# A change to a kernel

A Trainium2 kernel in raw Bass. Each change is traced through the code before it is run; then its result is given, and at the end why.

## The inputs

From the reference program:

~~~python
D_MODEL = 1024
BATCH = 1
SEQ = 256
DEPTH = 2
HEAD_DIM = 64
A_HEADS = 8
A_KV = 2
B_HEADS = 8
B_KV = 2
C_HEADS = 16
D_FF = 2816
GRID_W = 64
Q_BLOCK = 128
WINDOW = 128
NA_KH = 8
NA_KW = 16
ROPE_THETA = 10000.0
EPS = 1e-6
EVEN_IN = (A_HEADS + 2 * A_KV + B_HEADS + 2 * B_KV) * HEAD_DIM
EVEN_OUT = (A_HEADS + B_HEADS) * HEAD_DIM
ODD_IN = 3 * C_HEADS * HEAD_DIM
ODD_OUT = C_HEADS * HEAD_DIM
NEG_INF = -1e30
DEPTH_2 = 1
N_META = 16
BLK = 128
META_BLK = BLK
MLA_HEADS = 6
MLA_Q_RANK = 256
MLA_KV_RANK = 128
MLA_NOPE = 64
MLA_ROPE = 32
MLA_V = 64
DIFF_HEADS = 4
DIFF_QK = 32
DIFF_V = 2 * DIFF_QK
SWA_HEADS = 6
SWA_KV_HEADS = 2
SWA_HD = 64
REL_BUCKETS = 32
REL_MAX_DIST = 128
N_BIAS_HEADS = DIFF_HEADS + SWA_HEADS
D_FF_2 = -(-(8 * D_MODEL) // (3 * 256)) * 256
NEG_INF_2 = -1e30
D_IN = sum(IN_WIDTHS)
IN_OFFSETS = tuple(sum(IN_WIDTHS[:i + 1]) for i in range(len(IN_WIDTHS) - 1))
D_MIX = MLA_HEADS * MLA_V + DIFF_HEADS * DIFF_V + SWA_HEADS * SWA_HD
def setup_inputs(seed=0):
    out = dict(first_inputs(seed))
    for name, value in second_inputs(seed + 1).items():
        if name != "x":
            out[name + "_2"] = value
    return out
def setup_inputs(seed=0):
    import zlib
    import numpy as np
    out = dict(_drawn_inputs(seed))
    spreads = {}
    factors = {'a_q_norm': 5.744,
     'a_k_norm': 6.304,
     'b_sink': 8.0,
     'c_rel_bias': 2.761,
     'attn_norm_2': 3.943,
     'mla_q_norm_2': 8.0,
     'mla_kv_norm_2': 8.0,
     'diff_lambda_2': 64.0,
     'diff_subln_2': 39.177,
     'swa_sinks_2': 43.236,
     'ffn_norm_2': 4.041,
     'final_norm_2': 8.119}
    for name, (base, spread) in spreads.items():
        noise = np.random.default_rng([zlib.crc32(name.encode()), seed]).standard_normal(out[name].shape)
        drawn = base * np.exp(spread * noise) if base else spread * noise
        out[name] = __import__('jax').numpy.asarray(drawn.astype(out[name].dtype))
    for name, factor in factors.items():
        out[name] = (out[name] * factor).astype(out[name].dtype)
    return out
~~~

## The kernel

This version passes the check below. Parts that the changes do not touch are left out, as marked.

~~~python
import math
from contextlib import ExitStack
import numpy as np
import concourse.bass as bass
from concourse import mybir
F32 = mybir.dt.float32
F32R = mybir.dt.float32r
ACT = mybir.ActivationFunctionType
ALU = mybir.AluOpType
AX = mybir.AxisListType
P = 128
D = 1024
SEQ = 256
TT = SEQ // P
KT = D // P
FF = 2816
FT = FF // P
RING = 6
# ... lines 19 to 24 stand in the diff
KH, KW = 8, 16
META = 16
KEYS2 = SEQ + META
KEY_AT = (0, P + META)
META_AT = P
SEEN = (P + META, KEYS2)
NEG = -1e30
THETA = 10000.0
# ... lines 33 to 41 left out
ODD_GROUPS = [(c, 512) for c in range(2 * D, ODD_IN, 512)]
PAIRS = 8
# ... lines 44 to 57 left out
MROWS = 64
# ... lines 59 to 108 left out
def constants():
    parts = constant_parts()
# ... lines 111 to 120 left out
STEPS = [("ffn", 3 * FT), ("even", 12), ("out", KT), ("ffn", 3 * FT), ("ffn", 3 * FT), ("odd", 24),
         ("out", KT), ("ffn", 3 * FT), ("second", IN2_BLOCKS), ("out", KT), ("ffn", 3 * FT)]
FIRST = [sum(n for _, n in STEPS[:i]) for i in range(len(STEPS))]
BLOCKS = sum(n for _, n in STEPS)
# ... lines 125 to 149 left out
        at = [h in z for z in SWA_PAIRS].index(True)
# ... lines 151 to 157 left out
EVEN_U, ODD_U, SECOND_U = make_units()
# ... lines 159 to 164 left out
PAIR_NO, BANK_NO = {}, {}
# ... lines 166 to 198 left out
def build(nc, a, out):
    ctx = ExitStack()
    with ctx:
        def sb(name, shape, dt=F32):
            return ctx.enter_context(nc.sbuf_tensor("sb_" + name, shape, dt))
        def sem(name):
            return ctx.enter_context(nc.semaphore(name))
        w_raw = sb("w_raw", [P, RING, BLK])
        w_hi = sb("w_hi", [P, RING, BLK], F32R)
        w_lo = sb("w_lo", [P, RING, BLK], F32R)
# ... lines 209 to 221 left out
        small = sb("small", [P, 640])
# ... lines 223 to 232 left out
        gain_last = qt[:, 0:4, :].rearrange("p a c -> p (a c)")
# ... lines 234 to 240 left out
        gu = ctx.enter_context(nc.psum_tensor("gu", [P, 2, 2, 512], F32))
# ... lines 242 to 254 left out
        xn = flat[:, 3584:3584 + TT * D].rearrange("p (t c) -> p t c", t=TT)
# ... lines 256 to 266 left out
        inner_sq = flat[:, 0:2048].rearrange("p (b c) -> p b c", b=4)
# ... lines 268 to 291 left out
            return x[:, 2 * b:2 * b + 2, :].rearrange("p k c -> p (k c)")
        meta_x, meta_xn = mwork[:, 0:D], mwork[:, D:2 * D]
        sq_sum, mean_sq, rstd = small[:, 0:24], small[:, 24:48], small[:, 48:72]
        hsum, hmean, hrstd = small[:, 72:104], small[:, 104:136], small[:, 136:168]
        neg_max, p_sum, e_sink, p_rcp = (
            small[:, c:c + TT * N_PB].rearrange("p (b t) -> p b t", b=N_PB) for c in range(460, 460 + 4 * TT * N_PB, TT * N_PB))
        sinks, neg_sinks = small[:, 184:198], small[:, 200:214]
# ... lines 299 to 305 stand in the diff
        q_gain_col, q_gain_swap = small[:, 448:449], small[:, 449:450]
        cq_gain_col, ckv_gain_col = small[:, 456:458], small[:, 458:459]
        r_square, r_scale = small[:, 452:454], small[:, 454:456]
        k_gain, sub_gain = head_gain[:, 0:HD], head_gain[:, HD:2 * HD]
        loaded = [sem(f"loaded{i}") for i in range(RING)]
        gain_rows_loaded, gain_turned, gain_ready = sem("gain_rows_loaded"), sem("gain_turned"), sem("gain_ready")
        gains_loaded, ones_set = sem("gains_loaded"), sem("ones_set")
        bias_loaded = [sem(f"bias_loaded{i}") for i in range(N_BT)]
        x_loaded, consts_loaded, stored, dist_stored = sem("x_loaded"), sem("consts_loaded"), sem("stored"), sem("dist_stored")
        hi_done, lo_done, block_used = sem("hi_done"), sem("lo_done"), sem("block_used")
        squares, pool_step, rstd_ready, xn_ready = sem("squares"), sem("pool_step"), sem("rstd_ready"), sem("xn_ready")
        x_turned, h_hi, h_split, x_updated = sem("x_turned"), sem("h_hi"), sem("h_split"), sem("x_updated")
# ... lines 318 to 323 stand in the diff
        k_turned, k_copied, chunk_ready = sem("k_turned"), sem("k_copied"), sem("chunk_ready")
        latent_scaled, rot_copied, diff_scaled, diff_turned = sem("latent_scaled"), sem("rot_copied"), sem("diff_scaled"), sem("diff_turned")
        rot_half, w_qb_loaded = sem("rot_half"), sem("w_qb_loaded")
        meta_squares, meta_rstd, meta_xn_ready, meta_turned = sem("meta_squares"), sem("meta_rstd"), sem("meta_xn_ready"), sem("meta_turned")
        meta_hi, meta_split, out_squares, out_rstd = sem("meta_hi"), sem("meta_split"), sem("out_squares"), sem("out_rstd")
        half_copied, gu_summed, tanh_done, gated_ready = sem("half_copied"), sem("gu_summed"), sem("tanh_done"), sem("gated_ready")
        hidden_ready, hidden_hi, hidden_split = sem("hidden_ready"), sem("hidden_hi"), sem("hidden_split")
        y_first, dve_step, y_bank = sem("y_first"), sem("dve_step"), sem("y_bank")
        proj_ready, head_sums, head_rstd, prep_done = sem("proj_ready"), sem("head_sums"), sem("head_rstd"), sem("prep_done")
        meta_ready, job_done, job_copied = sem("meta_ready"), sem("job_done"), sem("job_copied")
        meta_exchanged, tile_out = sem("meta_exchanged"), sem("tile_out")
        scores_ready, max_ready, exp_ready = sem("scores_ready"), sem("max_ready"), sem("exp_ready")
        probs_ready, probs_turned, probs_t_ready = sem("probs_ready"), sem("probs_turned"), sem("probs_t_ready")
        pv_done, out_hi, out_split = sem("pv_done"), sem("out_hi"), sem("out_split")
        last_gain_loaded = sem("last_gain_loaded")
        q_table_loaded, even_row_made, even_row_copied = sem("q_table_loaded"), sem("even_row_made"), sem("even_row_copied")
        raw_copied, swapped, q_half, q_ready = sem("raw_copied"), sem("swapped"), sem("q_half"), sem("q_ready")
        keys_squared = sem("keys_squared")
        qk_ready, odd_row_made, odd_row_copied = sem("qk_ready"), sem("odd_row_made"), sem("odd_row_copied")
        near_gathered, near_loaded, near_masked, near_stored = sem("near_gathered"), sem("near_loaded"), sem("near_masked"), sem("near_stored")
        lam_sums, lam_exp, dist_done, dist_ready = sem("lam_sums"), sem("lam_exp"), sem("dist_done"), sem("dist_ready")
        tables_ready, diff_hi, diff_split = sem("tables_ready"), sem("diff_hi"), sem("diff_split")
        row_made, row_copied, scaled = sem("row_made"), sem("row_copied"), sem("scaled")
        expanded, ident_loaded = sem("expanded"), sem("ident_loaded")
        diff_copied, latent_made = sem("diff_copied"), sem("latent_made")
        latent_copied, latent_loaded = sem("latent_copied"), sem("latent_loaded")
# ... lines 350 to 388 left out
        def _(sp):
            def load(n, slot, src, width):
                if not isinstance(n, int) or n >= RING:
                    sp.wait_ge(lo_done, n - RING + 1)
                dst = w_raw[:, slot, 0:width[0] * width[1]].rearrange("p (k c) -> p k c", k=width[0])
                sp.dma_start(dst, src).then_inc(loaded[slot], 16)
# ... lines 395 to 422 left out
            for t in range(TT):
                sp.dma_start(x_rows[:, t, :], a["x"][0, t * P:(t + 1) * P, :]).then_inc(x_loaded, 16)
            for step in PLAN:
                if step[0] == "ffn":
                    ffn_loads(FIRST[step[1]], *FFN_W[step[2]])
                if step[0] == "mix":
# ... lines 429 to 439 left out
                    if step[2] == "second":
# ... lines 441 to 452 left out
                        for h0, h1 in SWA_PAIRS:
                            if h1 - h0 == 1:
                                load(n, n % RING, w_in_v[:, :, IN2_SQ + HD * h0:IN2_SQ + HD * h0 + P], (KT, P))
                            else:
                                sp.wait_ge(lo_done, n - RING + 1)
                                dst = w_raw[:, n % RING, :].rearrange("p (k c) -> p k c", k=KT)
                                for i, h in enumerate((h0, h1)):
                                    c0 = IN2_SQ + HD * h
                                    sp.dma_start(dst[:, :, HD * i:HD * i + HD], w_in_v[:, :, c0:c0 + HD]).then_inc(loaded[n % RING], 16)
# ... lines 462 to 466 left out
                    if step[2] == "odd":
                        for pair in range(PAIRS):
                            for c0 in (pair * P, D + pair * P):
                                load(n, n % RING, w_in_v[:, :, c0:c0 + P], (KT, P))
                                n += 1
                    for k in OUT_ORDER[step[2]]:
                        load(n, n % RING, w_out[k * P:(k + 1) * P, :].rearrange("p (k c) -> p k c", k=1), (1, D))
                        n += 1
# ... lines 475 to 481 stand in the diff
        def _(pool):
            steps = [0]
            def chain(ins):
                steps[0] += 1
                ins.then_inc(pool_step, 1)
                pool.wait_ge(pool_step, steps[0])
            def sum_inner_squares():
                acc = sq_acc[:, 1, :]
                pool.wait_ge(inner_squares, 2)
                chain(nc.gpsimd.tensor_tensor(acc, inner_sq[:, 0, :], inner_sq[:, 1, :], ALU.add))
                pool.wait_ge(inner_squares, 3)
                chain(nc.gpsimd.tensor_tensor(acc, acc, inner_sq[:, 2, :], ALU.add))
                pool.wait_ge(inner_squares, 4)
                chain(nc.gpsimd.tensor_tensor(acc, acc, inner_sq[:, 3, :], ALU.add))
                nc.gpsimd.tensor_tensor(acc[:, 0:SEQ], acc[:, 0:SEQ], acc[:, SEQ:2 * SEQ], ALU.add).then_inc(inner_added, 1)
            def power(dst, src, rows=P):
                return nc.gpsimd.tensor_tensor(dst, src, minus_half[0:rows, :].broadcast_to([rows, src.shape[1]]), ALU.pow)
            def norm_rstd(j):
                i, c = INDEX[j], RSTD_COL[j]
                if j == 0:
                    pool.wait_ge(row_squares, TT)
                    chain(nc.gpsimd.tensor_scalar(mean_sq[:, c:c + TT], sq_sum[:, c:c + TT], 1.0 / D, EPS, ALU.mult, ALU.add))
                    power(rstd[:, c:c + TT], mean_sq[:, c:c + TT]).then_inc(rstd_ready, 1)
# ... lines 505 to 518 left out
                power(rstd[:, c:c + TT], mean_sq[:, c:c + TT]).then_inc(rstd_ready, 1)
            def rows_rstd(done, count, rows, c, sem_out):
                pool.wait_ge(done, count)
                chain(nc.gpsimd.tensor_scalar(mean_sq[0:rows, c:c + 1], sq_sum[0:rows, c:c + 1], 1.0 / D, EPS, ALU.mult, ALU.add))
                power(rstd[0:rows, c:c + 1], mean_sq[0:rows, c:c + 1], rows).then_inc(sem_out, 1)
            def head_norm(count, c0, c1, width, rows=P):
                pool.wait_ge(head_sums, count)
# ... lines 526 to 566 left out
            def axial_keys():
# ... lines 568 to 571 left out
                parts = lambda z: z.rearrange("p (h a c) -> p h a c", h=2, a=2)
# ... lines 573 to 607 left out
            def near_table():
# ... lines 609 to 615 left out
                for g in range(2):
# ... lines 617 to 624 left out
                    for r in range(0, 4 * n_rows, 2):
                        nc.gpsimd.tensor_tensor(rows[:, r:r + 2], rows[:, r:r + 2], mask, ALU.add).then_inc(near_masked, 1)
# ... lines 627 to 633 left out
            def load_constants():
# ... lines 635 to 652 left out
                pool.dma_start(gain_meta, a["attn_norm_2"][0][None, :].broadcast_to([META, D])).then_inc(consts_loaded, 16)
# ... lines 654 to 714 left out
                    head_norm(6, 0, 2, 256)
                    head_norm(7, 2, 4, 128)
                    head_norm(8, 4, 5, 128, MROWS)
                    scale_latents()
                    turn_key_rows()
                    load_biases(BIASES["second"][0] + N_BT + 3, N_BIAS - N_BT - 3)
                    head_norm(9, 8, 16, HD)
# ... lines 722 to 729 stand in the diff
            def split_hi(n, slot, loads, w=BLK, first=False):
                act.wait_ge(loaded[slot], 16 * loads)
                if not first:
                    act.wait_ge(block_used, n - RING + 1)
                nc.scalar.activation(w_hi[:, slot, 0:w], w_raw[:, slot, 0:w], ACT.Copy).then_inc(hi_done, 1)
            def split_any(n):
                if n < BLOCKS:
                    split_hi(n, n % RING, loads_of(n), WIDTH_OF[n], n < RING)
            def norm(j):
                i, g = INDEX[j], GAIN_COL[j]
                if j == 0:
                    c = RSTD_COL[0]
                    def squares_of(t):
                        nc.scalar.activation(xn[:, t, :], x_rows[:, t, :], ACT.Square, accum_out=sq_sum[:, c + t:c + t + 1]).then_inc(row_squares, 1)
                    def gained(b):
                        act.wait_ge(x_turned, b + 1)
                        for e in range(2):
                            k = 2 * b + e
                            nc.scalar.activation(act_t[:, k, 0:SEQ], y[:, b, e * SEQ:(e + 1) * SEQ], ACT.Copy, scale=gain_t[:, g + k:g + k + 1]).then_inc(h_hi, 1)
# ... lines 749 to 764 left out
                for b in range(4):
                    act.wait_ge(x_updated, 4 * i + b + 1)
                    for k in (2 * b, 2 * b + 1):
                        nc.scalar.activation(act_t[:, k, 0:SEQ], x[:, k, :], ACT.Copy, scale=gain_t[:, g + k:g + k + 1]).then_inc(h_hi, 1)
                    nc.scalar.activation(x_sq[:, b, :], x_bank(b), ACT.Square).then_inc(squares, 1)
                if j == 7:
                    g6 = GAIN_COL[INNER]
                    for b in range(4):
                        for c, k in enumerate((2 * b, 2 * b + 1)):
                            ins = nc.scalar.activation(inner_sq[:, b, c * SEQ:(c + 1) * SEQ], x[:, k, :], ACT.Square, scale=gain_t[:, g6 + k:g6 + k + 1])
                        ins.then_inc(inner_squares, 1)
            def meta_square():
                act.wait_ge(consts_loaded, 16 * N_CONSTS)
                c = RSTD_COL[META_NORM]
                nc.scalar.activation(meta_xn[0:META, :], meta_x[0:META, :], ACT.Square, accum_out=sq_sum[0:META, c:c + 1]).then_inc(meta_squares, 1)
            def meta_to_hi():
                act.wait_ge(meta_turned, 1)
                src = y[:, 2, 0:KT * META].rearrange("p (k c) -> p k c", k=KT)
                for d in range(2):
                    ins = nc.scalar.activation(meta_v[:, :, d, d, :], src, ACT.Copy)
                ins.then_inc(meta_hi, 1)
            def final_norm():
                c = RSTD_COL[FINAL]
                act.wait_ge(y_first, 1)
                nc.scalar.activation(xn[:, 0, :], y[:, 0:2, :].rearrange("p h c -> p (h c)"), ACT.Square,
# ... lines 790 to 802 stand in the diff
            def tanh(tile, b):
                act.wait_ge(scaled, tile * 2 + 1)
                nc.scalar.activation(tanhs[:, b, :], sums[:, b, 0, :], ACT.Tanh, scale=0.5).then_inc(tanh_done, 1)
            def hidden_to_hi(tile, n_free, b, h=None):
                act.wait_ge(hidden_ready, tile + 1)
                if n_free is not None:
                    act.wait_ge(block_used, n_free + 1)
                nc.scalar.activation(hid_t[:, b if h is None else h, 0, :], hidden[:, b, :], ACT.Copy).then_inc(hidden_hi, 1)
            def ffn(n0, tile0):
# ... lines 812 to 815 left out
                nc.scalar.activation(rstd_row, y[:, 0, 0:SEQ], ACT.Copy).then_inc(row_copied, 1)
# ... lines 817 to 855 left out
            def exp(un):
# ... lines 857 to 859 left out
                if plain:
                    act.wait_ge(head_rstd, 2 + un.out[0])
                    scales = query_scale(un)
                    for t in range(TT):
                        ins = nc.scalar.activation(prob[:, b, t, 0:SEQ], gu[:, un.u % 2, 0, t * SEQ:(t + 1) * SEQ], ACT.Exp,
                                                   scale=scales[:, t:t + 1], bias=neg_max[:, b, t:t + 1], accum_out=p_sum[:, b, t:t + 1])
                    ins.then_inc(exp_ready, 1)
                    return
                for t in range(TT):
                    w = width_of(un, t)
                    ins = nc.scalar.activation(prob[:, b, t, 0:w], prob[:, b, t, 0:w], ACT.Exp,
                                               bias=neg_max[:, b, t:t + 1], accum_out=p_sum[:, b, t:t + 1])
# ... lines 872 to 874 left out
            def copy_probs(un):
# ... lines 876 to 882 left out
                ins = nc.scalar.activation(prob_t[:, un.t % 2, 0:w], y[:, turn_bank(un), 0:w], ACT.Copy)
                if un.diff:
                    ins = nc.scalar.activation(prob_t[0:META, un.t % 2, 2 * SEQ:], y[0:META, 1 - turn_bank(un), 0:SEQ], ACT.Copy)
                ins.then_inc(probs_t_ready, 1)
            def finish_unit(un):
                if un.diff:
                    act.wait_ge(pv_done, un.t + 1)
                    h = un.diff[0]
                    dst = work[:, :, S_DO + HD * h:S_DO + HD * h + HD]
                    nc.scalar.activation(dst, y[:, 2 + out_bank(un), 0:P].rearrange("p (t c) -> p t c", t=TT), ACT.Copy).then_inc(diff_copied, 1)
                elif un.u in PAIR_NO:
                    act.wait_ge(pv_done, un.t + 1)
# ... lines 895 to 904 stand in the diff
                    if j >= 0:
                        copy_probs(ODD_U[2 * j])
                        copy_probs(ODD_U[2 * j + 1])
                    if -1 <= j < PAIRS - 1:
                        exp(ODD_U[2 * j + 2])
                        exp(ODD_U[2 * j + 3])
                    if j < PAIRS - 2:
                        split_any(n + 1)
                        n += 2
                finish_unit(ODD_U[-1])
                return n
            def latent_copy(step):
                act.wait_ge(latent_made, step + 1)
                bank = gu[:, latent_bank(step), 1, :]
                if step == 0:
                    for k in range(2):
                        ins = nc.scalar.activation(q_latent[:, k * SEQ:(k + 1) * SEQ], bank[:, k * SEQ:(k + 1) * SEQ], ACT.Copy,
                                                   scale=cq_gain_col[:, k:k + 1])
                elif step == 1:
                    ins = nc.scalar.activation(kv_latent, bank[:, 0:KEYS2], ACT.Copy, scale=ckv_gain_col)
                elif step == 2:
                    ins = nc.scalar.activation(kt[:, 6, :], bank[:, 0:KEYS2], ACT.Copy)
# ... lines 927 to 940 left out
            def second_mix(n0):
# ... lines 942 to 948 left out
                act.wait_ge(block_used, n0 + 4)
# ... lines 950 to 957 left out
                nc.scalar.activation(row6, y[:, 0, SEQ:2 * SEQ], ACT.Copy).then_inc(rows_copied, 1)
                split(5)
                for c in range(2):
                    act.wait_ge(k_turned, c + 1)
                    nc.scalar.activation(kt[:, c, :], y[:, 2 + c, 0:KEYS2], ACT.Copy).then_inc(k_copied, 1)
# ... lines 963 to 966 left out
                for j, pair in enumerate(SECOND_PAIRS):
# ... lines 968 to 971 left out
                    if j == 1:
                        act.wait_ge(block_used, n0 + 10)
# ... lines 974 to 976 left out
                        nc.scalar.activation(wcol(1, S_CQ, 416), gu[:, 1, 1, 0:416], ACT.Copy, scale=over_rms[1]).then_inc(tile_out, 1)
                        act.wait_ge(meta_ready, 3)
                        nc.scalar.activation(wcol(0, S_CQ, 416), gu[:, 0, 1, 0:416], ACT.Copy, scale=over_rms[0]).then_inc(proj_ready, 1)
                    if j == 2:
                        act.wait_ge(block_used, n0 + 12)
# ... lines 982 to 985 left out
                    if j == 3:
                        act.wait_ge(k_turned, 3)
                        nc.scalar.activation(kt[:, 2, :], gu[:, 1, 1, 0:KEYS2], ACT.Copy).then_inc(k_copied, 1)
# ... lines 989 to 998 left out
                    if j == 6:
                        for i in range(2):
                            act.wait_ge(diff_turned, i + 1)
                            nc.scalar.activation(out_pair("second", 3 + i)[:, 0:SEQ], y[:, diff_bank(i), 0:SEQ], ACT.Copy).then_inc(diff_hi, 1)
# ... lines 1003 to 1005 left out
                    if j == 1:
# ... lines 1007 to 1012 left out
                        nc.scalar.activation(mwork[0:MROWS, M_SQ:M_SQ + P], mwork[0:MROWS, M_CKV:M_CKV + P], ACT.Square,
                                             accum_out=hsum[0:MROWS, 4:5]).then_inc(head_sums, 1)
# ... lines 1015 to 1022 left out
            def even_mix(n0):
# ... lines 1024 to 1029 left out
                act.wait_ge(block_used, n0 + 2)
# ... lines 1031 to 1034 left out
                nc.scalar.activation(row6, y[:, 0, 0:SEQ], ACT.Copy).then_inc(even_row_copied, 1)
# ... lines 1036 to 1039 left out
                act.wait_ge(block_used, n0 + 4)
# ... lines 1041 to 1043 left out
                def raw(c):
                    act.wait_ge(block_used, n0 + 4 + c + 1)
# ... lines 1046 to 1053 left out
                def keys(i):
# ... lines 1055 to 1057 left out
                    nc.scalar.activation(kt[:, at:at + 2, 0:SEQ], key_bank(i).rearrange("p (a c) -> p a c", a=2), ACT.Copy).then_inc(job_copied, 1)
# ... lines 1059 to 1086 left out
            def mix(kind, n0):
# ... lines 1088 to 1097 left out
                for j, (c0, w) in enumerate(groups):
# ... lines 1099 to 1103 left out
                    act.wait_ge(block_used, n0 + 4 * j + 4)
# ... lines 1105 to 1108 left out
                    if kind == "odd" and j == 0:
                        act.wait_ge(odd_row_made, 1)
                        nc.scalar.activation(row6, y[:, 0, 0:SEQ], ACT.Copy).then_inc(odd_row_copied, 1)
# ... lines 1112 to 1137 left out
        def _(dve):
            steps = [0]
            def chain(ins):
                steps[0] += 1
                ins.then_inc(dve_step, 1)
                dve.wait_ge(dve_step, steps[0])
# ... lines 1144 to 1147 left out
            def split_any(n):
                if n < BLOCKS:
                    split_lo(n, n % RING, WIDTH_OF[n])
# ... lines 1151 to 1159 left out
            def to_x(version, b, scale):
# ... lines 1161 to 1163 left out
                else:
                    if b < 3:
                        dve.wait_ge(y_bank, 3 * (version - 1) + b + 1)
                    else:
                        dve.wait_ge(block_used, BLOCKS_BEFORE[version])
# ... lines 1169 to 1204 left out
            def add_squares(j):
# ... lines 1206 to 1212 left out
                nc.vector.tensor_tensor(acc[:, 0:SEQ], acc[:, 0:SEQ], acc[:, SEQ:2 * SEQ], ALU.add).then_inc(sums_added, 1)
            def mean_of(j):
# ... lines 1215 to 1220 left out
                else:
                    ins = nc.vector.tensor_scalar(mean_sq[:, c:c + TT], y[:, 0, 0:TT], 1.0 / D, EPS, ALU.mult, ALU.add)
# ... lines 1223 to 1230 left out
            def meta_norm():
                dve.wait_ge(meta_rstd, 1)
                c = RSTD_COL[META_NORM]
                nc.vector.scalar_tensor_tensor(out=meta_xn[0:META, :], in0=meta_x[0:META, :], scalar=rstd[0:META, c:c + 1],
# ... lines 1235 to 1237 left out
                src = y[:, 2, 0:KT * META].rearrange("p (k c) -> p k c", k=KT)
                for d in range(2):
                    ins = nc.vector.tensor_tensor(meta_v[:, :, d, 1 - d, :], src, meta_v[:, :, d, d, :].bitcast(F32), ALU.subtract)
                ins.then_inc(meta_split, 1)
            def final_norm():
                dve.wait_ge(last_gain_loaded, 16)
                c = RSTD_COL[FINAL]
# ... lines 1245 to 1257 stand in the diff
            def over_rms_of(tile, b, w):
                dve.wait_ge(gu_summed, tile * 2 + (w + 1))
                nc.vector.tensor_tensor(sums[:, b, w, :], sums[:, b, w, :], rstd_row, ALU.mult).then_inc(scaled, 1)
            def gate(tile, b):
                dve.wait_ge(tanh_done, tile + 1)
                nc.vector.scalar_tensor_tensor(out=gated[:, b, :], in0=tanhs[:, b, :], scalar=1.0, in1=sums[:, b, 0, :],
                                               op0=ALU.add, op1=ALU.mult).then_inc(gated_ready, 1)
# ... lines 1265 to 1331 left out
            def head_sums_of(c0, n, s0):
                sums_v = hsum[:, s0:s0 + TT * n].rearrange("p (t h) -> p t h", t=TT)
                nc.vector.tensor_reduce(sums_v, heads_of(c0, n), AX.X, ALU.add).then_inc(head_sums, 1)
# ... lines 1335 to 1340 left out
            def even_groups(n0):
# ... lines 1342 to 1351 left out
                def turn_query(c):
# ... lines 1353 to 1361 left out
                    nc.vector.tensor_tensor(qt[:, (c + 4) % 8, :], work[:, 0, E_Q1:E_Q1 + SEQ], work[:, 0, E_Q2:E_Q2 + SEQ],
                                            ALU.add).then_inc(q_ready, 1)
# ... lines 1364 to 1407 left out
            def chunk_out(c, n0):
                dve.wait_ge(block_used, n0 + CHUNK_BLOCK[c] + 1)
                nc.vector.scalar_tensor_tensor(out=qt[:, c, :], in0=gu[:, CHUNK_BANK[c], 1, 0:SEQ], scalar=(DQK if c < 2 else HD) ** -0.5,
                                               in1=row7, op0=ALU.mult, op1=ALU.mult).then_inc(chunk_ready, 1)
            def turn_rot(i):
# ... lines 1413 to 1418 left out
                nc.vector.tensor_tensor(qt[0:rows, 8 + i, :], tmp[:, 0:SEQ], tmp[:, SEQ:], ALU.add).then_inc(rot_copied, 1)
# ... lines 1420 to 1426 left out
            def second_mix(n0):
                def split(m):
                    split_any(n0 + AHEAD + m)
                def add_metas(i):
                    parts = [[(1, M_DK, 512, y[:, 1, :])], [(2, M_CKV + 96, 64, gu[:, 1, 1, 416:480]), (3, M_CKV, 96, gu[:, 0, 1, 416:512])],
                             [(4, M_SK, 256, gu[:, 0, 1, 0:256])]][i]
                    for done, c0, w, src in parts:
                        dve.wait_ge(meta_exchanged, done)
                        z = mwork[0:MROWS, c0:c0 + w]
                        nc.vector.tensor_tensor(z, src[0:MROWS, :], z, ALU.add).then_inc(meta_ready, 1)
# ... lines 1437 to 1527 left out
            def normalise(un):
# ... lines 1529 to 1536 left out
                if un.diff and un.diff[1]:
                    chain(nc.vector.tensor_scalar(p_rcp[:, b, :], p_rcp[:, b, :], lam, None, ALU.mult))
                    for t in range(TT):
                        w = width_of(un, t)
                        ins = nc.vector.scalar_tensor_tensor(out=prob[:, b, t, 0:w], in0=prob[:, b, t, 0:w], scalar=p_rcp[:, b, t:t + 1],
                                                             in1=prob[:, (b - 1) % N_PB, t, 0:w], op0=ALU.mult, op1=ALU.add)
# ... lines 1543 to 1550 left out
            def pair_lo(un):
                dve.wait_ge(out_hi, PAIR_NO[un.u] + 1)
                dst = out_of(un)
                nc.vector.tensor_tensor(dst[:, SEQ:], y[:, 2 + out_bank(un), 0:SEQ], dst[:, 0:SEQ].bitcast(F32),
                                        ALU.subtract).then_inc(out_split, 1)
            def to_heads(c, n0):
                dve.wait_ge(block_used, n0 + 9 + c)
                dst = (qt if c % 2 == 0 else kt)[:, c // 2, 0:SEQ]
                nc.vector.scalar_tensor_tensor(out=dst, in0=gu[:, c % 2, 1, 0:SEQ], scalar=HD ** -0.5 if c % 2 == 0 else 1.0,
                                               in1=row6, op0=ALU.mult, op1=ALU.mult).then_inc(qk_ready, 1)
# ... lines 1561 to 1571 stand in the diff
                        for un in ODD_U[2 * j + 2:2 * j + 4]:
                            normalise(un)
                    if j == PAIRS - 2:
                        split_any(n)
                        n += 1
                    if j < PAIRS - 2:
                        to_heads(2 * j + 5, n0)
                        split_any(n + 1)
                        n += 2
                pair_lo(ODD_U[-1])
                return n
            diff_out = work[:, :, S_DO:S_DO + DIFF_H * HD].rearrange("p t (h c) -> p t h c", c=HD)
            def diff_sums():
# ... lines 1585 to 1589 left out
                nc.vector.tensor_reduce(hsum[:, 8:16].rearrange("p (t h) -> p t h", t=TT), tmp, AX.X, ALU.add).then_inc(head_sums, 1)
# ... lines 1591 to 1605 left out
            def sinks_lambda_distances():
# ... lines 1607 to 1610 left out
                nc.vector.tensor_reduce(lam_s, lam_prod.rearrange("p (a c) -> p a c", a=2), AX.X, ALU.add).then_inc(lam_sums, 1)
# ... lines 1612 to 1642 left out
            scale = 1.0
            for step in PLAN:
# ... lines 1645 to 1663 left out
                if step[0] == "ffn":
                    ffn(FIRST[step[1]], FT * step[2])
                    scale = 0.5
                if step[0] == "mix":
                    mix(step[2], FIRST[step[1]])
                    scale = 1.0
            final_norm()
        @block.tensor
        def _(pe):
# ... lines 1673 to 1699 left out
            def first_tile(n, j):
                i = INDEX[j]
                for k in range(KT):
                    pe.wait_ge(h_split, 8 * i + k + 1)
                    for w in range(2):
# ... lines 1705 to 1707 left out
                        cols = slice(k * P, (k + 1) * P)
                        parts = [(w_hi, 2 * SEQ), (w_lo, SEQ)]
# ... lines 1710 to 1714 left out
                        if k == KT - 1:
                            ins.then_inc(block_used, 1)
            def opening_tile():
# ... lines 1718 to 1722 left out
                def low(w, ks):
# ... lines 1724 to 1726 left out
                    if k == KT - 1:
                        ins.then_inc(block_used, 1)
# ... lines 1729 to 1735 left out
            def gate_up(n, slot, tile, b, between=None, at=0):
                for w in range(2):
# ... lines 1738 to 1741 left out
                    for k in range(KT):
                        if between and (w, k) == (at, KT - 2):
                            between()
                        cols = slice(k * P, (k + 1) * P)
                        parts = [(w_hi, 2 * SEQ), (w_lo, SEQ)]
# ... lines 1747 to 1751 left out
                    ins.then_inc(block_used, 1)
            def cols_block(n, slot, rhs_hi, rhs_lo, first):
                s = slot % RING
                pe.wait_ge(lo_done, n + 1)
                for b in range(4):
                    for c in range(2):
                        cols = slice((2 * b + c) * P, (2 * b + c + 1) * P)
# ... lines 1759 to 1761 left out
                ins.then_inc(block_used, 1)
# ... lines 1763 to 1769 left out
            def half_block(n, kind, at, banks):
# ... lines 1771 to 1774 left out
                for b in banks:
                    for c in range(2):
                        cols = slice((2 * b + c) * P, (2 * b + c + 1) * P)
# ... lines 1778 to 1780 left out
                if banks[-1] == 3:
                    ins.then_inc(block_used, 1)
            def last_cols(n, parts, order, done, kind="ffn"):
                waited = []
                for f, b in order:
# ... lines 1786 to 1791 left out
                    last = f == len(parts) - 1
                    for c in range(2):
                        cols = slice((2 * b + c) * P, (2 * b + c + 1) * P)
                        for i, (part, rhs) in enumerate(((w_hi, rhs_hi), (w_hi, rhs_lo), (w_lo, rhs_hi))):
                            ins = nc.tensor.matmul(mixed(kind, b)[:, c * SEQ:(c + 1) * SEQ], part[:, s, cols], rhs,
                                                   start=False, stop=(last and i == 2), skip_group_check=True)
                    if last and b < 3:
                        ins.then_inc(y_bank, 1)
                    if b == 3:
                        ins.then_inc(block_used, 1)
            def last_rows(n, parts, done):
                for t in range(TT):
                    tok = slice(t * P, (t + 1) * P)
                    for f, (lhs_hi, lhs_lo) in enumerate(parts):
                        s = (n + f) % RING
                        if t == 0:
                            done(f)
                            pe.wait_ge(lo_done, n + f + 1)
                        last = f == len(parts) - 1
                        for i, (lhs, part) in enumerate(((lhs_hi, w_hi), (lhs_hi, w_lo), (lhs_lo, w_hi))):
                            for h in range(2 if t == 0 else 1):
                                ins = nc.tensor.matmul(y[:, 2 * t + h, :], lhs[:, tok], part[:, s, h * 512:(h + 1) * 512],
# ... lines 1814 to 1825 stand in the diff
                for t in range(TT):
                    tok = slice(t * P, (t + 1) * P)
                    for i, (lhs, part) in enumerate(((lhs_hi, w_hi), (lhs_hi, w_lo), (lhs_lo, w_hi))):
                        for h in range(2):
                            ins = nc.tensor.matmul(y[:, 2 * t + h, :], lhs[:, tok], part[:, s, h * 512:(h + 1) * 512],
                                                   start=False, stop=False, skip_group_check=True)
                ins.then_inc(block_used, 1)
            def add_x():
                for t in range(TT):
                    for h in range(2):
                        for c in range(4):
                            nc.tensor.matmul(y[:, 2 * t + h, c * P:(c + 1) * P], x[:, 4 * h + c, t * P:(t + 1) * P], ident,
                                             start=(c == 0), stop=False, is_transpose=True, skip_group_check=True)
            def ffn(n0, tile0, j):
# ... lines 1840 to 1885 left out
                parts = [(hid_t[:, h, 0, :], hid_t[:, h, 1, :]) for h in (1, 0, 2)]
                done = lambda f: pe.wait_ge(hidden_split, tile0 + FT - 3 + f + 1)
# ... lines 1888 to 1891 left out
            def project(kind, n0, j):
                _, groups, _, _, g0 = MIX[kind]
                for g, (c0, w) in enumerate(groups):
                    if g >= 2:
                        pe.wait_ge(proj_ready, g0 + g - 1)
                    for q in range(4):
# ... lines 1898 to 1910 left out
                        ins.then_inc(block_used, 1)
# ... lines 1912 to 1920 left out
            def second_rows(n0, first, blocks, w, tokens, metas, free=(), meta_free=()):
# ... lines 1922 to 1924 left out
                for q in range(blocks):
# ... lines 1926 to 1950 left out
                    ins.then_inc(block_used, 1)
                    yield q
            def second_chunk(c, n0):
# ... lines 1954 to 1964 left out
                for k in range(KT):
                    cols = slice(k * P, (k + 1) * P)
# ... lines 1967 to 1970 left out
                ins.then_inc(block_used, 1)
# ... lines 1972 to 2020 left out
            def second_values(j):
# ... lines 2022 to 2036 left out
                for c, q0, at in ((0, 0, 0), (1, P, SEQ)):
                    for un in units:
                        half = slice(HD * un.out[1], HD * un.out[1] + HD)
                        nc.tensor.matmul(y[half, 2 + out_bank(un), q0:SEQ], values_of(un, c), prob_t[:, un.t % 2, at:at + SEQ - q0],
                                         start=(c == 0), stop=False, skip_group_check=True)
                for un in units:
                    half = slice(HD * un.out[1], HD * un.out[1] + HD)
                    rows = slice(32 * un.out[1], 32 * un.out[1] + META)
                    nc.tensor.matmul(y[half, 2 + out_bank(un), 0:SEQ], values_of(un, 2, rows), prob_t[rows, :, 3 * P:4 * P],
                                     start=False, stop=True, skip_group_check=True).then_inc(pv_done, 1)
            def latent(step):
                bank = gu[:, latent_bank(step), 1, :]
# ... lines 2049 to 2087 left out
            def odd_chunk(c, n0):
                n = n0 + 8 + c
                s = n % RING
                pe.wait_ge(lo_done, n + 1)
                if c < 2:
                    pe.wait_ge(proj_ready, MIX["odd"][4] + c + 1)
                else:
                    pe.wait_ge(qk_ready, c - 1)
                for k in range(KT):
                    cols = slice(k * P, (k + 1) * P)
                    hi, lo = act_t[:, k, 0:SEQ], act_t[:, k, SEQ:]
                    for i, (part, rhs) in enumerate(((w_hi, hi), (w_hi, lo), (w_lo, hi))):
                        ins = nc.tensor.matmul(gu[:, c % 2, 1, 0:SEQ], part[:, s, cols], rhs,
                                               start=(k == 0 and i == 0), stop=(k == KT - 1 and i == 2))
                ins.then_inc(block_used, 1)
            def pair_scores(units):
# ... lines 2104 to 2109 left out
                for t in range(TT):
                    for un in units:
                        rows = slice(un.base, un.base + un.rows)
                        ins = nc.tensor.matmul(gu[:, un.u % 2, 0, t * SEQ:(t + 1) * SEQ], qt[rows, un.q, t * P:(t + 1) * P],
                                               kt[rows, un.k, 0:SEQ], start=(t == 0), stop=True, skip_group_check=True)
# ... lines 2115 to 2125 left out
            def pair_values(units):
# ... lines 2127 to 2129 left out
                for c in range(2):
                    for un in units:
                        half = un.out[1]
                        ins = nc.tensor.matmul(y[HD * half:HD * half + HD, 2 + out_bank(un), 0:SEQ], values_of(un, c),
                                               prob_t[:, un.t % 2, c * SEQ:(c + 1) * SEQ], start=(c == 0), stop=(c == 1))
                        if c == 1:
                            ins.then_inc(pv_done, 1)
# ... lines 2137 to 2146 stand in the diff
                    if j == PAIRS - 2:
                        half_block(n0 + 24, "odd", 0, (0, 1))
                        half_block(n0 + 24, "odd", 1, (0, 1))
                    if j == PAIRS - 1:
                        half_block(n0 + 24, "odd", 3, (0, 1))
                        half_block(n0 + 24, "odd", 4, (0, 1))
                    if j >= 0:
                        for un in pair(j):
                            pair_turn(un)
                    if j < PAIRS - 2:
                        odd_chunk(2 * j + 5, n0)
                    if j == PAIRS - 2:
                        half_block(n0 + 24, "odd", 2, (0, 1))
                half_block(n0 + 24, "odd", 5, (0, 1))
                pair_values(pair(PAIRS - 1))
            def even_rows(n0, g):
                for q in range(2):
# ... lines 2164 to 2166 left out
                    for kk in range(4):
# ... lines 2168 to 2176 left out
                        if kk == 3:
                            ins.then_inc(block_used, 1)
# ... lines 2179 to 2192 left out
            def even_query(c, n0, between=None):
# ... lines 2194 to 2200 left out
                for k in range(KT):
                    if between and k == KT // 2:
                        between()
                    cols = slice(k * P, (k + 1) * P)
# ... lines 2205 to 2208 left out
                ins.then_inc(block_used, 1)
# ... lines 2210 to 2231 left out
            def even_mix(n0):
# ... lines 2233 to 2249 left out
                for j in range(PAIRS):
# ... lines 2251 to 2262 left out
                    if j == 5:
                        pe.wait_ge(raw_copied, PAIRS)
                        half_block(n0 + 12, "even", 0, (0,))
                        half_block(n0 + 12, "even", 1, (0,))
                        pe.wait_ge(q_ready, PAIRS)
# ... lines 2268 to 2282 left out
            for un in ALL_UNITS:
                if un.u == DIFF_BEFORE:
                    for pair in range(2):
                        bank = BANK_NO["turned", pair] % 2
                        diff_bank_wait[pair] = last_user[bank]
# ... lines 2288 to 2290 left out
                bank = out_bank(un)
                waits = []
                if un.u not in PAIR_NO and bank in last_user:
                    waits.append(last_user[bank])
# ... lines 2295 to 2426 left out
~~~

## The check

Each version is built for the chip and then run in the instruction-level simulator with its race detector on. The run must end, and the outputs must be finite and agree with the reference within bounds. A version can fail by a data race, a semaphore race, a deadlock, NaN or inf, wrong values, a read of memory that it has not written, or a refusal by the build. The simulator fills memory that was never written with NaN and refuses most reads of bytes that still belong to an earlier tile.

## Change 1, to the kernel above

~~~diff
--- before.py
+++ after.py
@@ -19,6 +19,7 @@
 BLK = 1024
 AHEAD = 5
 EPS = 1e-6
+LOW = 384
 HD = 64
 GRID_W = 64
 ROWS = SEQ // GRID_W
@@ -299,7 +300,8 @@
         lam_e, lam = small[:, 216:218], small[:, 218:219]
         lam_s = small[:, 220:222]
         minus_half = small[:, 222:223]
-        last_means = small[:, 214:216]
+        last_means, mean_rest = small[:, 214:216], small[:, 450:451]
+        mean_end = small[:, 451:452]
         meta_prob = small[:, 512:640].rearrange("p (b h t c) -> p b h t c", b=2, h=2, t=TT)
         lam_in = small[:, 224:352]
         lam_prod = small[:, 352:416]
@@ -318,6 +320,7 @@
         inner_squares, inner_added = sem("inner_squares"), sem("inner_added")
         row_squares = sem("row_squares")
         sums_added, sums_made, mean_ready = sem("sums_added"), sem("sums_made"), sem("mean_ready")
+        last_half, last_mean = sem("last_half"), sem("last_mean")
         last_squares, last_gained, low_ready, high_ready, low_stored = (
             sem("last_squares"), sem("last_gained"), sem("low_ready"), sem("high_ready"), sem("low_stored"))
         rows_made, rows_copied, x_scaled = sem("rows_made"), sem("rows_copied"), sem("x_scaled")
@@ -475,7 +478,7 @@
             sp.wait_ge(xn_ready, 1)
             sp.dma_start(out[0, 0:P, :], xn[:, 0, :]).then_inc(stored, 16)
             sp.wait_ge(high_ready, 1)
-            sp.dma_start(out[0, P:2 * P, 512:1024], xn[:, 1, 512:1024]).then_inc(stored, 16)
+            sp.dma_start(out[0, P:2 * P, LOW:D], xn[:, 1, LOW:D]).then_inc(stored, 16)
             sp.wait_ge(stored, 16 * 2)
             sp.wait_ge(low_stored, 16)
         @block.gpsimd
@@ -722,8 +725,7 @@
             pool.dma_start(gain_last, a["final_norm_2"][None, :].broadcast_to([P, D])).then_inc(last_gain_loaded, 16)
             c = RSTD_COL[FINAL]
             rows_rstd(out_squares, 1, P, c, out_rstd)
-            pool.wait_ge(last_squares, 2)
-            chain(nc.gpsimd.tensor_scalar(mean_sq[:, c + 1:c + 2], last_means[:, 0:1], last_means[:, 1:2], EPS, ALU.add, ALU.add))
+            pool.wait_ge(last_mean, 1)
             power(rstd[:, c + 1:c + 2], mean_sq[:, c + 1:c + 2]).then_inc(out_rstd, 1)
         @block.scalar
         def _(act):
@@ -790,13 +792,15 @@
                                      accum_out=sq_sum[:, c:c + 1]).then_inc(out_squares, 1)
                 act.wait_ge(y_first, 2)
                 nc.scalar.activation(inner_sq[:, 0, :], y[:, 2, :], ACT.Square, scale=D ** -0.5, accum_out=last_means[:, 0:1]).then_inc(last_squares, 1)
+                act.wait_ge(last_half, 1)
+                nc.scalar.activation(inner_sq[:, 1, 0:SEQ], y[:, 3, 0:SEQ], ACT.Square, scale=D ** -0.5, accum_out=last_means[:, 1:2]).then_inc(last_squares, 1)
                 act.wait_ge(block_used, BLOCKS)
-                nc.scalar.activation(inner_sq[:, 1, :], y[:, 3, :], ACT.Square, scale=D ** -0.5, accum_out=last_means[:, 1:2]).then_inc(last_squares, 1)
+                nc.scalar.activation(inner_sq[:, 1, SEQ:], y[:, 3, SEQ:], ACT.Square, scale=D ** -0.5, accum_out=mean_end).then_inc(last_squares, 1)
                 act.wait_ge(out_rstd, 2)
                 act.wait_ge(last_gained, 1)
-                nc.scalar.activation(xn[:, 1, 0:512], xn[:, 1, 0:512], ACT.Copy, scale=rstd[:, c + 1:c + 2]).then_inc(low_ready, 1)
+                nc.scalar.activation(xn[:, 1, 0:LOW], xn[:, 1, 0:LOW], ACT.Copy, scale=rstd[:, c + 1:c + 2]).then_inc(low_ready, 1)
                 act.wait_ge(low_ready, 1)
-                act.dma_start(out[0, P:2 * P, 0:512], xn[:, 1, 0:512]).then_inc(low_stored, 16)
+                act.dma_start(out[0, P:2 * P, 0:LOW], xn[:, 1, 0:LOW]).then_inc(low_stored, 16)
             def copy_half(n, b, w):
                 act.wait_ge(block_used, n + 1)
                 nc.scalar.activation(halves[:, b, w, :], gu[:, b, w, SEQ:2 * SEQ], ACT.Copy).then_inc(half_copied, 1)
@@ -895,10 +899,10 @@
                     nc.scalar.activation(out_of(un)[:, 0:SEQ], y[:, 2 + out_bank(un), 0:SEQ], ACT.Copy).then_inc(out_hi, 1)
             def odd_attention(n):
                 for j in range(-2, PAIRS):
+                    if j < PAIRS - 2:
+                        split_any(n)
                     if j >= 1:
                         finish_unit(ODD_U[2 * j - 1])
-                    if j < PAIRS - 2:
-                        split_any(n)
                     if j == PAIRS - 1:
                         split_any(n)
                         n += 1
@@ -1245,13 +1249,17 @@
                 dve.wait_ge(out_rstd, 1)
                 nc.vector.scalar_tensor_tensor(out=xn[:, 0, :], in0=y[:, 0:2, :].rearrange("p h c -> p (h c)"),
                                                scalar=rstd[:, c:c + 1], in1=gain_last, op0=ALU.mult, op1=ALU.mult).then_inc(xn_ready, 1)
-                for h in range(2):
-                    cols = slice(h * 512, (h + 1) * 512)
-                    dve.wait_ge(last_squares, h + 1)
-                    nc.vector.tensor_tensor(xn[:, 1, cols], y[:, 2 + h, :], gain_last[:, cols], ALU.mult).then_inc(last_gained, 1)
+                for done, count, bank, c0, w in ((y_first, 2, 2, 0, 512), (last_half, 1, 3, 0, SEQ), (block_used, BLOCKS, 3, SEQ, SEQ)):
+                    dve.wait_ge(done, count)
+                    at = (bank - 2) * 512 + c0
+                    nc.vector.tensor_tensor(xn[:, 1, at:at + w], y[:, bank, c0:c0 + w], gain_last[:, at:at + w], ALU.mult).then_inc(last_gained, 1)
+                dve.wait_ge(last_squares, 2)
+                chain(nc.vector.tensor_scalar(mean_rest, last_means[:, 0:1], last_means[:, 1:2], EPS, ALU.add, ALU.add))
+                dve.wait_ge(last_squares, 3)
+                nc.vector.tensor_scalar(mean_sq[:, c + 1:c + 2], mean_end, mean_rest, None, ALU.add).then_inc(last_mean, 1)
                 dve.wait_ge(out_rstd, 2)
-                dve.wait_ge(last_gained, 2)
-                nc.vector.tensor_scalar(xn[:, 1, 512:1024], xn[:, 1, 512:1024], rstd[:, c + 1:c + 2], None, ALU.mult).then_inc(high_ready, 1)
+                dve.wait_ge(last_gained, 3)
+                nc.vector.tensor_scalar(xn[:, 1, LOW:D], xn[:, 1, LOW:D], rstd[:, c + 1:c + 2], None, ALU.mult).then_inc(high_ready, 1)
             def add_half(tile, b, w):
                 dve.wait_ge(half_copied, tile * 2 + (w + 1))
                 nc.vector.tensor_tensor(sums[:, b, w, :], gu[:, b, w, 0:SEQ], halves[:, b, w, :], ALU.add).then_inc(gu_summed, 1)
@@ -1561,11 +1569,11 @@
             def odd_attention(n0, n):
                 dve.wait_ge(odd_row_copied, 1)
                 for j in range(-2, PAIRS):
-                    if j >= 1:
-                        pair_lo(ODD_U[2 * j - 1])
                     if j < PAIRS - 2:
                         to_heads(2 * j + 4, n0)
                         split_any(n)
+                    if j >= 1:
+                        pair_lo(ODD_U[2 * j - 1])
                     if -1 <= j < PAIRS - 1:
                         for un in ODD_U[2 * j + 2:2 * j + 4]:
                             scores(un)
@@ -1814,12 +1822,17 @@
                                                        start=False, stop=(last and i == 2), skip_group_check=True)
                         if last:
                             ins.then_inc(y_first, 1)
-                for f, (lhs_hi, lhs_lo) in enumerate(parts):
-                    s = (n + f) % RING
-                    for i, (lhs, part) in enumerate(((lhs_hi, w_hi), (lhs_hi, w_lo), (lhs_lo, w_hi))):
-                        ins = nc.tensor.matmul(y[:, 3, :], lhs[:, P:2 * P], part[:, s, 512:1024],
-                                               start=False, stop=(f == len(parts) - 1 and i == 2), skip_group_check=True)
-                    ins.then_inc(block_used, 1)
+                for half in range(2):
+                    for f, (lhs_hi, lhs_lo) in enumerate(parts):
+                        s = (n + f) % RING
+                        for i, (lhs, part) in enumerate(((lhs_hi, w_hi), (lhs_hi, w_lo), (lhs_lo, w_hi))):
+                            cols = slice(512 + half * SEQ, 512 + (half + 1) * SEQ)
+                            ins = nc.tensor.matmul(y[:, 3, half * SEQ:(half + 1) * SEQ], lhs[:, P:2 * P], part[:, s, cols],
+                                                   start=False, stop=(f == len(parts) - 1 and i == 2), skip_group_check=True)
+                        if half:
+                            ins.then_inc(block_used, 1)
+                    if half == 0:
+                        ins.then_inc(last_half, 1)
             def rows_block(n, slot, lhs_hi, lhs_lo):
                 s = slot % RING
                 pe.wait_ge(lo_done, n + 1)
@@ -2137,10 +2150,10 @@
             def odd_attention(n0):
                 pair = lambda j: ODD_U[2 * j:2 * j + 2]
                 for j in range(-2, PAIRS):
+                    if j < PAIRS - 2:
+                        odd_chunk(2 * j + 4, n0)
                     if j >= 1:
                         pair_values(pair(j - 1))
-                    if j < PAIRS - 2:
-                        odd_chunk(2 * j + 4, n0)
                     if -1 <= j < PAIRS - 1:
                         pe.wait_ge(qk_ready, 2 * j + 4)
                         pair_scores(pair(j + 1))
~~~

### Trace

**Step 1. The hunks.**
1. `LOW = 384`, a new constant.
2. `mean_rest = small[:, 450:451]` and `mean_end = small[:, 451:452]`, new columns.
3. New semaphores `last_half` and `last_mean`.
4. SP: the last store covers `xn[:, 1, 384:1024]`.
5. Pool: the mean sum is removed, and `power` waits on `last_mean >= 1`.
6. ACT `final_norm`: the bank 3 square is split in two, under `last_half` and `block_used`; the scale and store cover `0:384`.
7. ACT `odd_attention`: `split_any(n)` moves before `finish_unit`.
8. DVE `final_norm`: three gain products wait on `y_first`, `last_half` and `block_used` instead of `last_squares`; the mean is formed here; the scale covers `384:1024`.
9. DVE `odd_attention`: `pair_lo` moves after `to_heads` and `split_any(n)`.
10. PE `last_rows`: `y[:, 3, :]` is written in two halves of 256 columns; `last_half` follows half 0, `block_used` follows each part of half 1.
11. PE `odd_attention`: `odd_chunk(2j+4)` moves before `pair_values`.

**Step 2. The rule for banks.** The declaration of `y` is left out. It is a matmul output, and `y[:, 2 * t + h, :]` takes 512 columns of `part[:, s, h * 512:(h + 1) * 512]`. So each `y[:, b, :]` is 512 fp32 values, 2 KiB, one PSUM bank. The Trainium skill, on the page "PSUM — Partial Sum Buffer", states that any two different engines among TensorE, ScalarE and VectorE on one bank and quadrant at once collide. It counts a read against a read, and disjoint columns of the bank too. All accesses here cover 128 partitions, so all four quadrants.

**Step 3. PE `last_rows` by hand.** `parts` has three entries.
- t = 0 writes banks 0 and 1; `y_first` becomes 1.
- t = 1 writes bank 2 only (`range(1)`); `y_first` becomes 2.
- half 0: nine matmuls into `y[:, 3, 0:256]` from weight columns 512:768; the last one increments `last_half` to 1.
- half 1: nine matmuls into `y[:, 3, 256:512]` from columns 768:1024; `block_used` rises after f = 0, 1, 2 and ends at `BLOCKS`.

The count of `block_used` increments is three, as before. No PE wait stands between half 0 and half 1.

**Step 4. Bank 2: are the two readers ordered?** Before the change, DVE read `y[:, 2 + h, :]` after `dve.wait_ge(last_squares, h + 1)`, which put it after the ACT square of the same bank. That wait is removed. Now ACT runs `act.wait_ge(y_first, 2)` and reads `y[:, 2, :]`. DVE runs `dve.wait_ge(done, count)` with `(y_first, 2)` and reads `y[:, 2, 0:512]`.

DVE's earlier waits are `last_gain_loaded` and `out_rstd >= 1`. The latter follows `out_squares`, the ACT square of banks 0 and 1, which comes before the bank 2 square. So nothing ties the DVE product to the end of ACT's bank 2 read. In the other direction, ACT waits on `last_gained` only after all three squares. The two reads of bank 2 are unordered, and both are released by the same increment.

**Step 5. Bank 3: a reader against the PE.** After `last_half` reaches 1, ACT reads `y[:, 3, 0:SEQ]` for the second square. The PE goes straight on to write `y[:, 3, 256:512]`. Does any PE wait hold half 1 until `last_squares >= 2`? The loop `for half in range(2)` is printed whole and holds no wait. The ACT read and the PE writes share bank 3 with no order between them. The columns are disjoint, which step 2 shows does not help. The DVE product under `(last_half, 1, 3, 0, SEQ)` reads the same half with the same lack of order against the PE writes and against ACT's read.

**Step 6. Bank 3, last half.** At `block_used == BLOCKS` the PE has finished. ACT's third square and DVE's third product both read `y[:, 3, 256:512]` on that same count, a third unordered pair of readers.

**Step 7. New columns and the mean.** The neighbours are `q_gain_swap` at 449 and `r_square` at 452:454, so 450 and 451 are free among the printed names.
- `last_means[:, 0:1]` and `[:, 1:2]` are written by squares 1 and 2; the read follows `last_squares >= 2`.
- `mean_rest` is written inside `chain`, whose wait precedes its use as a scalar.
- `mean_end` is the accumulator of square 3, read after `last_squares >= 3`.

The total is bank 2 plus both halves of bank 3 plus `EPS`, each square scaled by `D ** -0.5` inside, the same mean as before. Both pointer scalars are fp32 SBUF columns from partition 0. Pool's `power` follows `last_mean`, and `out_rstd` reaches 2.

**Step 8. Cycles in the final norm.** DVE's products wait on the PE only. ACT's squares wait on the PE only. The mean waits on ACT, Pool on DVE, and both scales on Pool. `last_gained` reaches 3 before `dve.wait_ge(last_gained, 3)`. The chain runs one way.

**Step 9. The split at 384.** ACT scales `xn[:, 1, 0:384]` after `last_gained >= 1`; the first product wrote 0:512 (`at = 0`, `w = 512`). The others write 512:768 and 768:1024. DVE scales 384:1024 after `last_gained >= 3`. The two scales and the two stores are disjoint and together cover 0:1024. `inner_sq` lies in `flat[:, 0:2048]` and `xn` starts at 3584, so they do not overlap.

**Step 10. The reordered odd attention.** For c >= 2, `odd_chunk(c)` waits `lo_done >= n0 + 9 + c` and `qk_ready >= c - 1`. At j = 1, c = 6 needs `qk_ready >= 5`, from `to_heads(4)` at DVE's j = 0 (`to_heads(5)` makes it 6). That depends on PE work of j = 0 only. DVE's `to_heads(6)` waits `block_used >= n0 + 15`, which chunk 6 (block n0 + 14) gives. Then `pair_lo` waits on `out_hi`, from ACT's `finish_unit`, which waits on `pv_done`.

ACT now runs `split_hi(n)` first, waiting `block_used >= n - 5`. The start value of n is left out. With `AHEAD = 5`, the freed block is at most the chunk the PE now runs first at the same j. At j = 5 chunk 14 precedes `pair_values(pair(4))` in the same way; at j = 6 and 7 the moved branch is skipped. `to_heads` writes `qt[:, 3]` while `pair_lo` writes `out_of(un)`, whose definition is left out, as are the waits of `pair_values`. The printed lines show no cycle.

**Step 11. Forecast.** The counts, operands and arithmetic close, and no hang shows. The bank accesses do not close. First met is the ACT and DVE pair on bank 2 after `y_first >= 2`, which lost its `last_squares` wait. Next come the ACT and DVE reads of bank 3 after `last_half` while the PE still writes that bank. No semaphore orders these on any schedule, so the run is expected to stop on a PSUM bank conflict.

Verdict before the run: it fails with a data race (chance of passing: 6 in 100).

### Result

The version failed with a data race.

~~~text
PsumBankConflict: PSUM bank conflict (core 0): Activation READ(y) and the earlier DVE READ(y) both use PSUM bank 6, partitions 0-31, and nothing orders them: the earlier instruction is DVE instruction #1861 and engine Activation is only synchronized with DVE instructions through #1859.
Prior Instruction I-4746 : DVE TensorTensor wait:S[y_first]>=2 out=[dt.float32@sb_work_set+4608:[[7744, 128], [1, 512]]] in=[dt.float32@y_set+1024:[[2048, 128], [1, 512]], dt.float32@sb_qt_set:[[2816, 128], [1, 512]]] op=AluOpType.mult  update:S[last_gained]++1
Current Instruction I-2537 : ACT Activation wait:S[y_first]>=2 out=[dt.float32@sb_work_set:[[7744, 128], [1, 512]], dt.float32@sb_small_set+214:[[640, 128], [1, 1]]] in=[dt.float32@y_set+1024:[[2048, 128], [1, 512]], 0, 0.03125, 0] func=ActivationFunctionType.Square  update:S[last_squares]++1
~~~

## Trying a fix

Step 4: DVE #1861 (I-4746) and ACT's I-2537 both read `y` bank 6 on `wait:S[y_first]>=2`, and Activation is synchronized only through DVE #1859. Steps 5 and 6 name the bank 3 slips, mended too, including PE half 1 against both readers of half 0.

~~~diff
--- before.py
+++ after.py
@@ -1250,5 +1250,5 @@
                 nc.vector.scalar_tensor_tensor(out=xn[:, 0, :], in0=y[:, 0:2, :].rearrange("p h c -> p (h c)"),
                                                scalar=rstd[:, c:c + 1], in1=gain_last, op0=ALU.mult, op1=ALU.mult).then_inc(xn_ready, 1)
-                for done, count, bank, c0, w in ((y_first, 2, 2, 0, 512), (last_half, 1, 3, 0, SEQ), (block_used, BLOCKS, 3, SEQ, SEQ)):
+                for done, count, bank, c0, w in ((last_squares, 1, 2, 0, 512), (last_squares, 2, 3, 0, SEQ), (last_squares, 3, 3, SEQ, SEQ)):
                     dve.wait_ge(done, count)
                     at = (bank - 2) * 512 + c0
@@ -1834,4 +1834,5 @@
                     if half == 0:
                         ins.then_inc(last_half, 1)
+                        pe.wait_ge(last_gained, 2)
             def rows_block(n, slot, lhs_hi, lhs_lo):
                 s = slot % RING
~~~

Each DVE product follows ACT's square of its columns. `last_gained >= 2` holds PE half 1 until both half 0 readers end, and `block_used` then orders ACT's third square after DVE's second product. The new PE wait needs only `y_first`, `last_half`, the first `out_rstd` and `last_gain_loaded`. The left-out wait before Pool's gain load could close a cycle if it counts the last blocks, which is unlikely. Columns 450 and 451 are a smaller risk. Chance of passing: 86 in 100.

The patched version passed the check.

The pass agrees with the added order closing the reported conflict. That the PE wait was needed for bank 3 is not shown alone, and nothing was run on a chip. The patch cures the fault but gives up the overlap of PE half 1 with half 0's readers. The forecast's "needs only" is false: `last_gained >= 2` also needs `last_squares >= 2` and, through Pool, `out_squares`. Its remark on Pool's gain load guessed at left-out lines, and no cycle appeared.

## Why change 1 failed

The rule comes from the Trainium skill, page "PSUM — Partial Sum Buffer": two different engines on one bank and quadrant at once collide, read against read and disjoint columns included. Before the change, `dve.wait_ge(last_squares, h + 1)` held each DVE product behind ACT's square of the same bank, and both readers of bank 3 came after the PE had finished it. The change put DVE's bank 2 product on `y_first >= 2`, the same count that releases ACT's square of that bank. On a chip the harm comes whenever two such accesses overlap: the same page reports status 1004 and mostly wrong data for colliding readers.

The trace in hindsight. Step 4 decided it, naming the removed `last_squares` wait; step 11 ranked it first.

Step 8 is false in "DVE's products wait on the PE only": they also stand behind `dve.wait_ge(out_rstd, 1)`, a Pool increment, and `last_gain_loaded`. No cycle follows from that.

Step 2 inferred the layout of `y` from its uses; the message's row of 2048 confirms four banks. Step 3 took three `parts` from `ffn`, with the call to `last_rows` left out. Step 10 guessed at the start of `n`.

The patched version keeps the three products, the mean of step 7, the split of step 9 and the reordered attention of step 10, and all of these passed with it. The bank 3 conflicts of steps 5 and 6 were mended in the same patch as bank 2, so neither was run separately.

To carry over. When a change moves a PSUM reader's wait from another reader's semaphore to the producer's, check whether ScalarE and VectorE are now released onto the same bank and quadrant together. When a matmul output is split by columns inside one bank, check that no reader is at work in the same bank and quadrant while the PE writes the rest: the reader waits for the PE to finish there, or the PE waits for the reader.
